# A change to a kernel

A Trainium2 kernel in Tile. Each change is traced through the code before it is run; then its result is given, and at the end why.

## The inputs

From the reference program:

~~~python
D_MODEL = 1024
BATCH = 1
SEQ = 512
DEPTH = 1
ATTN_HEADS = 8
ATTN_HEAD_DIM = 64
ATTN_WIDTH = ATTN_HEADS * ATTN_HEAD_DIM
KV_RANK = 256
IDX_HEADS = 8
IDX_DIM = 64
TOPK_MAX = 256
ATTN_QBLOCK = 64
N_BUCKETS = 32
MAX_DISTANCE = 128
SSM_HEADS = 16
SSM_HEAD_DIM = 64
SSM_INNER = SSM_HEADS * SSM_HEAD_DIM
SSM_GROUPS = 2
SSM_STATE = 128
CONV_WIDTH = 4
CONV_CH = SSM_INNER + 2 * SSM_GROUPS * SSM_STATE
SSD_CHUNK = 128
N_EXPERTS = 32
TOP_K = 4
D_EXPERT = D_MODEL
SWIGLU_LIMIT = 7.0
SWIGLU_ALPHA = 1.702
MOE_BLOCK = 128
EPS = 1e-6
SPLIT_SIZES = (ATTN_WIDTH, KV_RANK, IDX_HEADS * IDX_DIM, IDX_DIM, IDX_HEADS, SSM_INNER, CONV_CH, SSM_HEADS, 2 * D_MODEL)
D_IN = sum(SPLIT_SIZES)
kernel_name = 'hybrid_dsa_ssd_moe_adaln'
~~~

The reference program's inputs, by name, type and shape:

~~~text
x: float32 [1, 512, 1024]
c: float32 [1, 1024]
rel_bias: float32 [32, 8]
w_ada: float32 [1, 1024, 6144]
b_ada: float32 [1, 6144]
norm_mix: float32 [1, 1024]
norm_ffn: float32 [1, 1024]
w_in: float32 [1, 1024, 5976]
kv_norm: float32 [1, 256]
w_kv_up: float32 [1, 256, 1024]
q_norm: float32 [1, 64]
k_norm: float32 [1, 64]
idx_k_ln_w: float32 [1, 64]
idx_k_ln_b: float32 [1, 64]
w_attn_o: float32 [1, 512, 1024]
conv_w: float32 [1, 4, 1536]
conv_b: float32 [1, 1536]
dt_bias: float32 [1, 16]
a_log: float32 [1, 16]
d_skip: float32 [1, 16]
ssm_norm: float32 [1, 1024]
w_ssm_o: float32 [1, 1024, 1024]
w_out: float32 [1, 1024, 1024]
w_router: float32 [1, 1024, 32]
b_router: float32 [1, 32]
w_gu: float32 [1, 32, 1024, 2048]
b_gu: float32 [1, 32, 2048]
w_dn: float32 [1, 32, 1024, 1024]
b_dn: float32 [1, 32, 1024]
~~~

## The kernel

This version passes the check below. Parts that the changes do not touch are left out, as marked.

~~~python
import math
from contextlib import ExitStack
import numpy as np
import concourse.bacc as _bacc
import concourse.bass as bass
import concourse.tile as tile
from concourse import mybir
from concourse.bass_utils import run_bass_kernel_spmd
F32 = mybir.dt.float32
F32R = mybir.dt.float32r
BF = mybir.dt.bfloat16
I32 = mybir.dt.int32
U32 = mybir.dt.uint32
AF = mybir.ActivationFunctionType
OP = mybir.AluOpType
AX = mybir.AxisListType
PSUM = bass.MemoryType.PSUM
DRAM = bass.MemoryType.DRAM
P = 128
L = 512
NT = L // P
D = 1024
KD = D // P
NE = 32
FE = 1024
H = 8
HD = 64
EPS = 1e-6
NEG = -1e30
GONE = -3e38
XT_OFF = 127
ALPHA = 1.702
SILU7 = 7.0 * ALPHA / (1.0 + math.exp(-7.0 * ALPHA))
TBL = 640
SCRATCH = 4096
def _bucket(dist):
    n = np.maximum(dist, 0)
    nf = np.maximum(n, 1).astype(np.float32)
    large = 16 + (np.log(nf / np.float32(16)) / np.float32(math.log(8.0)) * np.float32(16)).astype(np.int32)
    return np.where(n < 16, n, np.minimum(large, 31))
def _pack(w, cols):
    k, n = w.shape
    return np.ascontiguousarray(
        w.reshape(k // P, P, n // cols, cols).transpose(2, 1, 0, 3)).reshape(n // cols, P, (k // P) * cols)
def _col(v):
    return np.ascontiguousarray(v.reshape(-1, P).T)
# ... lines 47 to 63 left out
def _layout(i):
# ... lines 65 to 74 left out
    gains = np.stack([np.tile(qn, 2), np.tile(kn, 2), np.tile(i["idx_k_ln_w"][0], 2), np.tile(i["idx_k_ln_b"][0], 2),
# ... lines 76 to 103 left out
def _bcast(ap_row, n):
    return bass.AP(tensor=ap_row.tensor, offset=ap_row.offset, ap=[[0, P], [1, n]])
class _Parts:
    def __init__(self, tiles, n):
        self.tiles, self.n = tiles, n
    def __getitem__(self, i):
        return self.tiles[i[1] // self.n][i[0], i[1] % self.n, i[2]]
def program(tc, A, dbg=None, upto=99):
    nc = tc.nc
    V, S, T, G = nc.vector, nc.scalar, nc.tensor, nc.gpsimd
# ... lines 114 to 116 left out
    with ctx:
        con = ctx.enter_context(tc.tile_pool(name="con", bufs=1))
        stm = ctx.enter_context(tc.tile_pool(name="stm", bufs=1))
        dr = ctx.enter_context(tc.tile_pool(name="dr", bufs=1, space=DRAM))
        cst = con.tile([P, 5 * P + 40], F32, name="cst")
# ... lines 122 to 128 left out
        cols = con.tile([P, 114], F32, name="cols")
# ... lines 130 to 132 left out
        identb = con.tile([P, P], BF, name="identb")
        V.tensor_copy(identb, ident)
        ones = con.tile([P, P], F32, name="ones")
        V.memset(ones, 1.0)
        aux = con.tile([P, NT, NE, 6], BF, name="aux")
        ranks = con.tile([P, 2, NT, NE], F32, name="ranks")
        rankm, gates = ranks[:, 0], ranks[:, 1]
        selr = con.tile([P, NE], F32R, name="selr")
        V.tensor_copy(selr, cst[:, 5 * P + 8:5 * P + 40])
        sel2 = con.tile([P, 2, NE], F32R, name="sel2")
# ... lines 143 to 145 left out
        h2d = dr.tile([L, D], F32, name="h2d")
        modd = dr.tile([4, D], F32, name="modd")
        def load(src, n=2048, pool=None):
            raw = (pool or stm).tile([P, 2048], F32, name="raw", tag="raw", bufs=RAW)
            nc.sync.dma_start(raw[:, 0:n], src)
            return raw
        def split(raw, n=2048, pin=False):
            hi = stm.tile([P, 2048], F32R, name="whi", tag="whi", bufs=HI)
            lo = stm.tile([P, 2048], F32R, name="wlo", tag="wlo", bufs=LO)
            S.activation(hi[:, 0:n], raw[:, 0:n], AF.Copy)
            i = V.tensor_tensor(lo[:, 0:n], raw[:, 0:n], hi[:, 0:n].bitcast(F32), op=OP.subtract)
            if pin:
                tc.keep_in_program_order(i)
            return hi, lo
        RAW, HI, LO, RAW2, HI2, R2, RAWP, EARLY = 2, 2, 2, 6, 2, 6, 1, 4
        NS, ZEND, LATE, XFIRST = (4, 13, (0, 2, 3, 2.5), True)
        SPLITS, PINS = (0, 0), False
        BGU = 4
        LPIN, HPIN = (False, False)
        PIECES = 4
        TAIL, CUT = 2, True
        WA = (0.1, 0.7, 0.9)
        WB_ = (0.5, 0.1, 0.3)
        WC = (0.3, 0.7, 0.7, 0.1)
        PIN = True
        ORDER = "L S s10 R s12 m s14 m s16 LT s20 c0 s22 K0 k0 s24 m K1 VT s26 c1 m k1 s30 Q0 s32 c2 m s34 c3 q0 s36 Q1 q1 m m c4 m c5 m"
        GATES = (1, 1, 0, 1, 0, 1, 1, 0, 1, 0, 1, 0, 0, 1, 0, 1)
        ATT = (4, 3)
        MIX = (1, 1, 0, 1, 0, 1, 1, 0, 1, 0, 1, 0)
        PS = {"mm": 2, "at": 2, "ac": 1, "ss": 2, "sy": 1}
        with ExitStack() as c1:
            W = c1.enter_context(tc.tile_pool(name="W", bufs=1))
            ps = c1.enter_context(tc.tile_pool(name="ps", bufs=2, space=PSUM))
            WB = ctx.enter_context(tc.tile_pool(name="WB", bufs=1, side="right"))
            c0 = ExitStack()
            WE = c0.enter_context(tc.tile_pool(name="WE", bufs=1, side="right"))
            def big(tag, shape, dt=F32):
                return (WE if tag in ("E", "V", "V2", "SC", "S8") else W).tile(shape, dt, name=f"b{tag}", tag=tag, bufs=1)
            def halves():
                return _Parts([WB.tile([P, 4, L], F32R, name=n, tag=n, bufs=1) for n in ("B0", "B1")], 4)
            def quarters():
                return _Parts([big(f"D{i}", [P, 2, L]) for i in range(4)], 2)
            def r2(shape=(P, 512), dt=F32, name="r2"):
                return W.tile(list(shape), dt, name=name, tag="r2", bufs=R2)
            def r4(shape=(P, 1024), dt=F32, name="r4"):
                return W.tile(list(shape), dt, name=name, tag="r4", bufs=2)
            def sm(shape, dt=F32, name="sm", bufs=2):
                return W.tile(list(shape), dt, name=name, tag=name, bufs=bufs)
            def pt(tag, shape=(P, 512), dt=F32):
                return ps.tile(list(shape), dt, name=tag, tag=tag, bufs=PS[tag])
            def rsqrt(a, n, name):
                y = sm([P, n], name=name + "y", bufs=1)
                t = sm([P, n], name=name + "t", bufs=1)
                V.tensor_scalar(y.bitcast(I32), a.bitcast(I32), 1, None, op0=OP.logical_shift_right)
                V.tensor_scalar(y.bitcast(I32), y.bitcast(I32), -1.0, float(0x5F3759DF), op0=OP.mult, op1=OP.add)
                for _ in range(3):
                    V.tensor_tensor(t, y, y, op=OP.mult)
                    V.scalar_tensor_tensor(t, t, -0.5, a, op0=OP.mult, op1=OP.mult)
                    V.scalar_tensor_tensor(y, t, 1.5, y, op0=OP.add, op1=OP.mult)
                return y
            def hilo(hi, lo, src, scale=None):
                if scale is None:
                    S.activation(hi, src, AF.Copy)
                    V.tensor_tensor(lo, src, hi.bitcast(F32), op=OP.subtract)
                else:
                    S.activation(hi, src, AF.Identity, bias=0.0, scale=scale)
                    V.scalar_tensor_tensor(lo, src, scale, hi.bitcast(F32), op0=OP.mult, op1=OP.subtract)
            def mac(acc, tiles):
                V.tensor_scalar(acc, part(tiles, 0), cond[:, 0:1], None, op0=OP.mult)
                for k in range(1, KD):
                    V.scalar_tensor_tensor(acc, part(tiles, k), cond[:, k:k + 1], acc, op0=OP.mult, op1=OP.add)
            def weave(*lists, at=None):
                steps = [((i + (at[n] if at else 0.5)) / len(ls), n, i) for n, ls in enumerate(lists) for i in range(len(ls))]
                for _, n, i in sorted(steps):
                    lists[n][i]()
            cmb = W.tile([P, P], BF, name="cmb")
            V.tensor_copy(cmb, cmask)
            def two(tag):
                t2 = big(tag, [P, 2, 2048])
                return [t2[:, 0]], [t2[:, 1]]
# ... lines 226 to 230 left out
            def ada_load(tiles, j):
                for i in range(2):
                    n = 2048 // len(tiles[i])
                    for h, tile_ in enumerate(tiles[i]):
                        nc.sync.dma_start(tile_, A["w_ada"][j + 4 * (1 - i)][:, h * n:(h + 1) * n])
                return tiles
            def part(tiles, k):
                n = KD // len(tiles)
                return tiles[k // n][:, (k % n) * 256:(k % n + 1) * 256]
# ... lines 240 to 245 left out
            heads = con.tile([P, 32], F32, name="heads")
            nc.scalar.dma_start(heads, _bcast(A["heads"], 32))
            rel = con.tile([32, 8], F32, name="rel")
# ... lines 249 to 251 left out
            cond = con.tile([P, KD], F32, name="cond")
# ... lines 253 to 268 left out
            mod1 = con.tile([P, 16], F32, name="mod1")
# ... lines 270 to 288 left out
            def modulate(j):
                for k in (2 * j, 2 * j + 1):
                    p = pt("at")
                    for t in range(NT):
                        T.transpose(p[:, t * P:(t + 1) * P], xs0[:, t, k * P:(k + 1) * P], ident)
                    S.activation(hT[0][:, k, :], p, AF.Identity, bias=mod1[:, k:k + 1], scale=mod1[:, 8 + k:9 + k])
                    f = r2()
                    S.activation(f, p, AF.Identity, bias=mod1[:, k:k + 1], scale=mod1[:, 8 + k:9 + k])
                    V.tensor_tensor(hT[1][:, k, :], f, hT[0][:, k, :].bitcast(F32), op=OP.subtract)
            def project(outs, ks):
                for k in ks:
                    for p, (wh, wl), step, c0, m in outs:
                        c = k * step + c0
                        T.matmul(p, wh[:, c:c + m], hT[0][:, k, :], start=(k == 0), stop=False)
                        T.matmul(p, wh[:, c:c + m], hT[1][:, k, :], start=False, stop=False)
                        T.matmul(p, wl[:, c:c + m], hT[0][:, k, :], start=False, stop=(k == KD - 1))
# ... lines 305 to 322 left out
            def tok(p, xT, t, w, cols_, nk=KD, c0=0, step=None):
                hi, lo = w
                step = step or cols_
                for k in range(nk):
                    a, b = xT[0][:, k, t * P:(t + 1) * P], xT[1][:, k, t * P:(t + 1) * P]
                    wh, wl = hi[:, k * step + c0:k * step + c0 + cols_], lo[:, k * step + c0:k * step + c0 + cols_]
                    T.matmul(p, a, wh, start=(k == 0), stop=False)
                    T.matmul(p, a, wl, start=False, stop=False)
                    T.matmul(p, b, wh, start=False, stop=(k == nk - 1))
            def chan(p, xT, w, c0, nk=KD, step=256):
                hi, lo = w
                for k in range(nk):
                    wh, wl = hi[:, k * step + c0:k * step + c0 + P], lo[:, k * step + c0:k * step + c0 + P]
                    T.matmul(p, wh, xT[0][:, k, :], start=(k == 0), stop=False)
                    T.matmul(p, wh, xT[1][:, k, :], start=False, stop=False)
                    T.matmul(p, wl, xT[0][:, k, :], start=False, stop=(k == nk - 1))
# ... lines 339 to 344 left out
            def advance():
                if loaded:
                    parted.append(split(loaded.pop(0)))
                if stream:
                    loaded.append(load(stream.pop(0)))
            def weights():
                advance()
                return parted.pop(0)
# ... lines 353 to 356 left out
            def px():
                turns[0] += 1
                return pt(("sy", "ac")[turns[0] % 2])
# ... lines 360 to 387 left out
            wi8 = W.tile([P, NT, 8], F32, name="wi8")
            V.tensor_scalar(wi8, s88[:, :, 64:72], 8 ** -0.5, None, op0=OP.mult)
            say("kiT", kiT, [P, L])
            tbd = dr.tile([H, TBL], F32, name="tbd")
            skd = dr.tile([H, P, TBL], F32, name="skd")
            def rel_table():
                row = r4((8, TBL))
                for c0 in (0, 320):
                    p = px()
                    T.matmul(p[0:8, 0:320], rel, hot[:, c0:c0 + 320], start=True, stop=True)
                    S.activation(row[:, c0:c0 + 320], p[0:8, 0:320], AF.Copy)
                nc.sync.dma_start(tbd, row)
                nc.sync.dma_start(skd, bass.AP(tensor=tbd.tensor, offset=tbd.offset, ap=[[TBL, H], [0, P], [1, TBL]]))
# ... lines 401 to 417 left out
            na = con.tile([P, 16], F32, name="na")
            dt_ = W.tile([P, NT, 16], F32, name="dt")
            acum, dec, expt = (W.tile([P, NT, 16], F32, name=n_) for n_ in ("acum", "dec", "expt"))
# ... lines 421 to 465 left out
            qk_gain = con.tile([P, 2], F32, name="qkg")
# ... lines 467 to 482 left out
            def latent_T(kvn):
                for k in range(2):
                    p = px()
                    for t in range(NT):
                        T.transpose(p[:, t * P:(t + 1) * P], kvn[:, t, k * P:(k + 1) * P], ident)
                    hilo(kvT[0][:, k, :], kvT[1][:, k, :], p, gain[:, 4 + k:5 + k])
# ... lines 489 to 503 left out
            def head_T(xq, which, b0):
                for b in range(2):
                    p2 = px()
                    for t in range(NT):
                        T.transpose(p2[:, t * P:(t + 1) * P], xq[:, t, b * P:(b + 1) * P], ident)
                    S.activation((qT if which == 0 else kT)[:, b0 + b, :], p2, AF.Identity, bias=0.0,
                                 scale=qk_gain[:, which:which + 1])
            cw = W.tile([P, 60], F32, name="cw")
# ... lines 512 to 547 left out
            def mod_load():
                ji = next(mods, None)
                if ji is not None:
                    raw = W.tile([P, 1024], F32, name="rawp", tag="rawp", bufs=RAWP)
                    (G if ji[0] else nc.sync).dma_start(raw, A["w_ada"][8 + ji[0]][:, ji[1] * 1024:(ji[1] + 1) * 1024])
                    arrived.append((*ji, raw))
# ... lines 554 to 566 left out
            def mod_row():
                j, acc = pending.pop(0)
                brow = sm([1, 256], name="brow", bufs=1)
                nc.sync.dma_start(brow, A["b_ada"][:, j * 256:(j + 1) * 256])
                p = pt("mm")
                T.matmul(p[0:1, 0:256], ones[:, 0:1], acc, start=True, stop=True)
                V.tensor_tensor(brow, p[0:1, 0:256], brow, op=OP.add)
                nc.sync.dma_start(modd[j // 4:j // 4 + 1, (j % 4) * 256:(j % 4 + 1) * 256], brow)
            def mod_step():
                if len(pending) > 1 and arrived[0][1] or pending and not arrived:
                    mod_row()
                if arrived:
                    mod_mac(*arrived.pop(0))
                mod_load()
            mod_load()
            env = {}
            def value(k, f):
                env[k] = f()
            def kv0():
                env["w"] = weights()
                env["K0"] = head_norm(kvT, env["w"], 2, 0, 1024)
            def vals():
                for t in range(NT):
                    p = pt("ss")
                    tok(p, kvT, t, env["w"], 512, nk=2, c0=512, step=1024)
                    S.activation(vt[:, t, :], p, AF.Copy)
            acts = dict(L=lambda: value("kvn", latent), S=steps, R=rel_table, LT=lambda: latent_T(env["kvn"]), K0=kv0,
                        k0=lambda: head_T(env["K0"], 1, 0), K1=lambda: value("K1", lambda: head_norm(kvT, env["w"], 2, 256, 1024)),
                        VT=vals, k1=lambda: head_T(env["K1"], 1, 2),
# ... lines 596 to 606 left out
            def te(shape=(P, 512)):
                return WE.tile(list(shape), F32, name="te", tag="te", bufs=6)
            mask = WE.tile([P, 3, L], BF, name="mask")
            def top8(qt, i):
                n = (qt + 1) * P
                sc = score[:, qt - 1, 0:n]
                m8 = sm([P, 8], name=f"m8_{qt}")
                tc.keep_in_program_order(V.max(out=m8, in_=sc))
                V.match_replace(out=sc, in_to_replace=m8, in_values=sc, imm_value=GONE)
                if i == 15:
                    V.tensor_scalar(mask[:, qt - 1, 0:n], sc, -2e38, NEG, op0=OP.is_gt, op1=OP.mult)
            cmt = W.tile([P, P], BF, name="cmt")
# ... lines 619 to 636 left out
            def inner(g):
                p = pt("ss", (P, NT, P))
                for c in range(NT):
                    cs = slice(c * P, (c + 1) * P)
                    T.matmul(p[:, c, :], bT[:, g, cs], cT[:, g, cs], start=True, stop=True)
                cbs[g] = big("K", [P, NT, P])
                S.activation(cbs[g], p, AF.Copy)
# ... lines 644 to 660 left out
            def ssd_sum(i):
                g = i // 4
                two_ = [(h, slice((h % 2) * 64, (h % 2) * 64 + 64), *terms.pop(h)) for h in (2 * i, 2 * i + 1)]
                yp = pt("sy")
                for c in range(NT):
                    cs = slice(c * P, (c + 1) * P)
                    for h, r, lm, ca in two_:
                        T.matmul(yp[r, cs], xdt[:, c, h * 64:(h + 1) * 64], lm[:, c, :], start=True, stop=(c == 0))
                    for h, r, lm, ca in two_ if c else ():
                        T.matmul(yp[r, cs], sts[:, slot[g][c - 1], (h % 8) * 64:(h % 8 + 1) * 64],
                                 ca[:, (c - 1) * P:c * P], start=False, stop=True)
                V.scalar_tensor_tensor(yD[:, i, :], yD[:, i, :], dskip[:, i:i + 1], yp, op0=OP.mult, op1=OP.add)
            gd = dr.tile([8, P, 2, L], F32, name="gd")
            def gate_chunk(j):
                w = weights()
                stg = r4((P, 2, L))
                for b in range(2):
                    if GATES[2 * j + b]:
                        mod_step()
                    p = pt("mm")
                    chan(p, hT, w, b * P)
                    S.activation(stg[:, b, :], p, AF.Tanh, scale=0.5)
                nc.sync.dma_start(gd[j], stg)
# ... lines 684 to 700 left out
            def att_logits(qt, h0):
                n = (qt + 1) * P
                if h0 == 0:
                    atts[qt] = pt("ac"), sm([P, 8], name="den")
                pair = [(h, slice((h % 2) * 64, (h % 2) * 64 + 64), pt("at")) for h in (h0, h0 + 1)]
                for h, r, p in pair:
                    T.matmul(p[:, 0:n], qT[r, h // 2, qt * P:(qt + 1) * P], kT[r, h // 2, 0:n], start=True, stop=False)
                for h, r, p in pair:
                    T.matmul(p[:, 0:n], identb, mask[:, qt - 1, 0:n] if qt else cmb, start=False, stop=True)
                for h, r, p in pair:
                    weighed(qt, h, n, p)
            def weighed(qt, h, n, p):
                e = te()
                mx = sm([P, 1], name="mx", bufs=4)
                V.tensor_tensor_reduce(e[:, 0:n], p[:, 0:n], rel_b[h][:, L - n:L], 1.0, GONE, op0=OP.add, op1=OP.max,
                                       accum_out=mx)
                V.tensor_scalar(mx, mx, -1.0, None, op0=OP.mult)
                S.activation(e[:, 0:n], e[:, 0:n], AF.Exp, bias=mx, accum_out=atts[qt][1][:, h:h + 1])
                atts[qt, h] = e
# ... lines 720 to 738 left out
            def att_T(qt):
                p2 = pt("ss")
                for b in range(4):
                    T.transpose(p2[:, b * P:(b + 1) * P],
                                atall[:, qt, 2 * b:2 * b + 2, :].rearrange("p a b -> p (a b)"), ident)
                hilo(aT[:, 0, :, qt * P:(qt + 1) * P], aT[:, 1, :, qt * P:(qt + 1) * P],
                     p2.rearrange("p (b q) -> p b q", q=P))
# ... lines 746 to 763 left out
            def group_sums():
                p = pt("sy")
                for t in range(NT):
                    for g in range(2):
                        n = 2 * t + g
                        T.matmul(p[:, n:n + 1], sg[:, g, t * P:(t + 1) * P], ones[:, 0:1], start=True, stop=True)
                ssg = sm([P, 8], name="ssg", bufs=1)
                V.tensor_scalar(ssg, p[:, 0:8], 1.0 / 512, EPS, op0=OP.mult, op1=OP.add)
                sqs["r"] = rsqrt(ssg, 8, "rg")
            def group_scale(ct):
                g = ct // 4
                if ct % 4 == 0:
                    sqs["p"] = p = pt("sy")
                    for t in range(NT):
                        T.transpose(p[:, t * P:(t + 1) * P], sqs["r"][:, 2 * t + g:2 * t + g + 1].to_broadcast([P, P]), ident)
                yv = yD[:, ct, :]
                V.scalar_tensor_tensor(yv, yv, ssmn[:, ct:ct + 1], sqs["p"], op0=OP.mult, op1=OP.mult)
                S.activation(yhi[:, ct, :], yv, AF.Copy)
                V.tensor_tensor(ylo[:, ct, :], yv, yhi[:, ct, :].bitcast(F32), op=OP.subtract)
# ... lines 783 to 801 left out
            M1 = ctx.enter_context(tc.tile_pool(name="M1", bufs=1, side="right", reuse_waits="tile"))
# ... lines 803 to 812 left out
            def mload():
# ... lines 814 to 820 left out
                else:
# ... lines 822 to 825 left out
                    raw = pool.tile([P, 2048], F32, name=name, tag=name, bufs=n)
                    nc.sync.dma_start(raw, src)
                ahead.append(raw)
            def first_split(pin):
                turn[1] += 1
                raw = ahead.pop(0)
                hi = stm.tile([P, 2048], F32R, name="whi", tag="whi", bufs=HI)
                lo = stm.tile([P, 2048], F32R, name="wlo", tag="wlo", bufs=LO)
                n = 2048 // PIECES
                for c in range(0, 2048, n):
                    cs = slice(c, c + n)
                    S.activation(hi[:, cs], raw[:, cs], AF.Copy)
                    V.tensor_tensor(lo[:, cs], raw[:, cs], hi[:, cs].bitcast(F32), op=OP.subtract)
                return hi, lo
            def biases(pool, name, n, temp, queue=nc.sync):
                b = pool.tile([P, n // 2], F32R, name=name)
# ... lines 842 to 854 left out
            def shares():
                tc.keep_in_program_order(V.tensor_tensor(gates, og, mskb, op=OP.mult))
                gs = M1.tile([P, NT], F32, name="gs")
                V.tensor_reduce(gs, gates, axis=AX.X, op=OP.add)
                V.reciprocal(gs, gs)
                V.tensor_tensor(gates, gates, gs[:, :, None].to_broadcast([P, NT, NE]), op=OP.mult)
                V.tensor_copy(aux[:, :, :, 3], gates)
                V.tensor_tensor(og, gates, aux[:, :, :, 3], op=OP.subtract)
                V.tensor_copy(aux[:, :, :, 4], og)
                V.tensor_tensor(og, og, aux[:, :, :, 4], op=OP.subtract)
                V.tensor_copy(aux[:, :, :, 5], og)
                say("gates", gates, [P, NT, NE])
            def one_hot(pool, e):
                hot = pool.tile([P, NT, P], BF, name="hot", tag="hot", bufs=1 if pool is M1 else 2)
                tc.keep_in_program_order(
                    V.tensor_tensor(hot, iota[:, None, :].to_broadcast([P, NT, P]),
                                    rankm[:, :, e:e + 1].to_broadcast([P, NT, P]), op=OP.is_equal))
                return hot
# ... lines 873 to 897 left out
            half_ = con.tile([P, 1], F32, name="half")
# ... lines 899 to 940 left out
            brc = con.tile([NE, 1], F32, name="brc")
            nc.sync.dma_start(brc, A["b_r"].rearrange("a e -> e a"))
            bfc = con.tile([P, KD], F32, name="bfc")
# ... lines 944 to 947 left out
            og = M1.tile([P, NT, NE], F32, name="og")
            mx8 = con.tile([P, NT, 8], F32, name="mx8")
            crow = con.tile([P, NE], F32, name="crow")
            mskb = con.tile([P, NT, NE], BF, name="mskb")
# ... lines 952 to 963 left out
                def squared():
                    S.activation(r2((P, 256)), xm[:, t, js], AF.Square, accum_out=ssx[:, t, j:j + 1])
                    if j == 3:
                        G.dma_start(out[t * P:(t + 1) * P, :], xm[:, t, :])
                def turned():
                    p = pt("at")
                    for b in range(2):
                        T.transpose(p[:, b * P:(b + 1) * P], xa[:, b * P:(b + 1) * P], ident)
                    xT[0] = r2((P, 256))
                    S.activation(xT[0], p[:, 0:256], AF.Copy)
                def routed():
                    for b in range(2):
                        k = 2 * j + b
                        T.matmul(plg[t][0:NE, 0:P], wr[:, k, :], xT[0][:, b * P:(b + 1) * P],
                                 start=(k == 0), stop=(k == KD - 1))
                    if j == 3:
                        largest(t)
# ... lines 981 to 984 left out
            def turn_due(end=False):
                due.sort(key=lambda d: d[0])
                while due and (end or due[0][0] < item[0]):
                    due.pop(0)[1]()
# ... lines 989 to 1028 left out
            cc = con.tile([NE, 1], F32, name="cc")
# ... lines 1030 to 1033 left out
            trib, oneb = con.tile([P, P], BF, name="trib"), con.tile([P, P], BF, name="oneb")
# ... lines 1035 to 1041 left out
            for t in range(NT):
                xas[t] = r4() if t % 2 else W.tile([P, D], F32, name="rawp", tag="rawp", bufs=RAWP)
# ... lines 1044 to 1064 left out
            cnt = M1.tile([P, NE], F32, name="cnt")
# ... lines 1066 to 1071 left out
        def block_parts(M, mp, nbuf):
            def mt(shape, dt=F32, name="t", bufs=None):
                return M.tile(list(shape), dt, name=name, tag=name, bufs=bufs or nbuf)
            def picked(hots, name, bufs, c):
                n = len(hots)
                p = mp.tile([P, 512], F32, name=name, tag=name, bufs=bufs)[:, 0:3 * n].rearrange("p (e c) -> p e c", c=3)
                for i, (hot, aux_of) in enumerate(hots):
                    for t in range(NT):
                        T.matmul(p[:, i, :], hot[:, t, :], aux_of(t)[:, c:c + 3], start=(t == 0), stop=(t == NT - 1))
                return p.rearrange("p e c -> p c e")
            def slots(hots):
                n = len(hots)
                q = mt([P, 8, n], name="q", bufs=nbuf + 2)
                V.tensor_copy(q[:, 0:3, :], picked(hots, "mi", 1, 0))
                return rows_of(q, n)
            def rows_of(q, n):
                gi, si = mt([P, n], I32, name="gi", bufs=nbuf + 2), mt([P, n], I32, name="si", bufs=nbuf + 2)
                V.scalar_tensor_tensor(q[:, 6], q[:, 0], 128.0, q[:, 1], op0=OP.mult, op1=OP.add)
                V.tensor_copy(gi, q[:, 6])
                V.tensor_scalar(q[:, 7], q[:, 2], cm512, c512, op0=OP.mult, op1=OP.add)
                V.tensor_tensor(si, q[:, 6], q[:, 7], op=OP.add)
                return q, gi, si
            def share(hots, q):
                V.tensor_copy(q[:, 3:6, :], picked(hots, "dn", 2, 3))
                return share_of(q, len(hots))
            def share_of(q, n):
                gate = mt([P, n], name="gate", bufs=nbuf + 2)
                V.tensor_tensor(gate, q[:, 3], q[:, 4], op=OP.add)
                V.tensor_tensor(gate, gate, q[:, 5], op=OP.add)
                return gate
            def transposed(src, name, split_=True, b=None, into=None, scale=1.0):
                if into is None:
                    hi = mt([P, KD, P], F32R if split_ else F32, name=name + "h", bufs=nbuf)
                    lo = mt([P, KD, P], F32R, name=name + "l", bufs=nbuf) if split_ else None
                else:
                    hi, lo = into
                for b in range(2) if b is None else (b,):
                    p = mp.tile([P, 4, P], F32, name="tr", tag="tr", bufs=2)
                    for k in range(4):
                        T.transpose(p[:, k, :], src[:, (4 * b + k) * P:(4 * b + k + 1) * P], ident)
                    S.activation(hi[:, 4 * b:4 * b + 4, :], p, AF.Copy, scale=scale)
                    if split_ and scale == 1.0:
                        V.tensor_tensor(lo[:, 4 * b:4 * b + 4, :], p, hi[:, 4 * b:4 * b + 4, :].bitcast(F32),
                                        op=OP.subtract)
                    elif split_:
                        V.scalar_tensor_tensor(lo[:, 4 * b:4 * b + 4, :], p, scale,
                                               hi[:, 4 * b:4 * b + 4, :].bitcast(F32), op0=OP.mult, op1=OP.subtract)
                return hi, lo
            def gated(act, p):
                S.activation(act, p, AF.Silu, scale=ALPHA)
            def upped(u, p, act):
                V.tensor_scalar(u, p, 8.0, -6.0, op0=OP.min, op1=OP.max)
                V.scalar_tensor_tensor(act, act, SILU7, u, op0=OP.min, op1=OP.mult)
            def put(y, si, out=out):
                return G.indirect_dma_start(out=out, out_offset=bass.IndirectOffsetOnAxis(ap=si, axis=0), in_=y,
                                     in_offset=None, compute_op=OP.add)
            def all_picked(p, i, hot, aux_of):
                for t in range(NT):
                    T.matmul(p[:, i, :], hot[:, t, :], aux_of(t), start=(t == 0), stop=(t == NT - 1))
            def all_of(p, n):
                q = mt([P, 8, n], name="q", bufs=nbuf + 2)
                V.tensor_copy(q[:, 0:6, :], p.rearrange("p e c -> p c e"))
                q, gi, si = rows_of(q, n)
                return gi, si, share_of(q, n)
            return slots, share, transposed, gated, upped, put, all_picked, all_of
        with ExitStack() as c2:
            M = c2.enter_context(tc.tile_pool(name="M", bufs=1, reuse_waits="tile"))
            mp = c2.enter_context(tc.tile_pool(name="mp", bufs=1, space=PSUM, reuse_waits="tile"))
            def msplit(raw, pin=False):
                turn[1] += 1
                if (turn[1] - 1) % (HI + HI2) < HI:
                    pool, n_, n = stm, "w", (HI, LO)
                else:
                    pool, n_, n = M, "m", (HI2, HI2)
                hi = pool.tile([P, 2048], F32R, name=n_ + "hi", tag=n_ + "hi", bufs=n[0])
                lo = pool.tile([P, 2048], F32R, name=n_ + "lo", tag=n_ + "lo", bufs=n[1])
                step = 512 if turn[1] > 12 * NE - TAIL else 2048
                for c in range(0, 2048, step):
                    cs = slice(c, c + step)
                    S.activation(hi[:, cs], raw[:, cs], AF.Copy)
                    i = V.tensor_tensor(lo[:, cs], raw[:, cs], hi[:, cs].bitcast(F32), op=OP.subtract)
                    if pin or turn[1] <= EARLY:
                        tc.keep_in_program_order(i)
                return hi, lo
            def mt(shape, dt=F32, name="t", bufs=2):
                return M.tile(list(shape), dt, name=name, tag=name, bufs=bufs)
            def refill(pin=False):
                if ahead:
                    parted.append(msplit(ahead.pop(0), pin))
                mload()
            def weights():
                refill()
                return parted.pop(0)
            more, cum = (M1.tile([P, NE], F32, name=n_) for n_ in ("more", "cum"))
            nbt = M1.tile([P, 1], I32, name="nbt")
            for _ in range(RAW):
                mload()
            slots, share, transposed, gated, upped, put, all_picked, all_of = block_parts(M, mp, 2)
            def three(x, b, e, c0, tag, bufs):
                p = mp.tile([P, 512], F32, name=tag, tag=tag, bufs=bufs)
                if b is not None:
                    half, c = divmod(c0, b.shape[1])
                    T.matmul(p, sel2[:, half, e:e + 1].to_broadcast([P, P]), b[:, c:c + 512], start=True, stop=False)
                for i in range(2):
                    hi, lo = weights()
                    for k in range(4):
                        ws, kk = slice(k * 512, (k + 1) * 512), 4 * i + k
                        T.matmul(p, x[0][:, kk, :], hi[:, ws], start=(b is None and kk == 0), stop=False)
                        T.matmul(p, x[0][:, kk, :], lo[:, ws], start=False, stop=False)
                        T.matmul(p, x[1][:, kk, :], hi[:, ws], start=False, stop=(kk == KD - 1))
                return p
            groups = {0: [1, 2]}
            groups.update({e: list(range(e + 3, min(e + 7, NE))) for e in range(1, NE - 3, 4)})
            info = {}
            def route(es):
                hots = [(hot0 if e == 0 else one_hot(M, e), lambda t, e=e: aux[:, t, e, :]) for e in es]
                q, gi, si = slots(hots)
                for i, e in enumerate(es):
                    info[e] = gi[:, i:i + 1], si[:, i:i + 1], (hots, q, i)
            def gates_of(es):
                hots, q, _ = info[es[0]][2]
                gate = share(hots, q)
                for i, e in enumerate(es):
                    info[e] = *info[e][0:2], gate[:, i:i + 1]
            def gather(e):
                xg = mt([P, D], name="xg", bufs=2)
                G.indirect_dma_start(out=xg, out_offset=None, in_=h2d,
                                     in_offset=bass.IndirectOffsetOnAxis(ap=info[e][0], axis=0))
                return xg
            def down(e, aT, y, n):
                ns = slice(n * 512, (n + 1) * 512)
                p = three(aT, None, e, n * 512, "dn", 2)
                V.scalar_tensor_tensor(y[:, ns], p, info[e][2], gf[:, ns], op0=OP.mult, op1=OP.mult)
            spare = {}
            def sized(name):
                return spare[name].pop(0) if spare[name] else mt([P, D], name=name, bufs=2 if name == "y" else 1)
            def shared_biases():
                b = mt([P, KD, P], F32R, name="ah").rearrange("p k c -> p (k c)")
                raw = sized("y")
                for r in range(0, 96, 32):
                    G.dma_start(raw[r:r + 32, :], A["b_dn"])
                tc.keep_in_program_order(V.memset(raw[96:P, :], 0.0))
                S.activation(b, raw, AF.Copy)
                V.tensor_tensor(b[32:64, :], raw[32:64, :], b[32:64, :].bitcast(F32), op=OP.subtract)
                gg = mt([P, 2, NT, P], F32R, name="al")
                gc, gT = gg[:, 0].rearrange("p t (a e) -> p t a e", e=NE), gg[:, 1]
                V.memset(gc[:, :, 3, :].bitcast(F32), 0.0)
                for a in range(2):
                    V.tensor_copy(gc[:, :, a, :], gates)
                V.tensor_tensor(gc[:, :, 2, :], gates, gc[:, :, 0, :].bitcast(F32), op=OP.subtract)
                p = mp.tile([P, NT, P], F32, name="tr", tag="tr", bufs=2)
                for t in range(NT):
                    T.transpose(p[:, t, :], gg[:, 0, t, :].bitcast(F32), ident)
                S.activation(gT, p, AF.Copy)
                return gT, b
            def shared_down(t, gT, b):
                y = mt([P, D], name="xg", bufs=2) if t < 2 else sized("y")
                for n in range(2):
                    ns = slice(n * 512, (n + 1) * 512)
                    p = mp.tile([P, 512], F32, name="dn", tag="dn", bufs=2)
                    T.matmul(p, gT[:, t, :], b[:, ns], start=True, stop=True)
                    V.tensor_tensor(y[:, ns], p, gf[:, ns], op=OP.mult)
                G.dma_start(out[t * P:(t + 1) * P, :], y, accum_op=OP.add)
            route([0])
            xg = gather(0)
            gf = mt([P, D], name="gf", bufs=1)
            spare.update(act=[mt([P, FE], name="act", bufs=1)], y=[mt([P, D], name="y", bufs=2) for _ in range(2)])
            parted += [msplit(ahead.pop(0)) for _ in range(EARLY - sum(SPLITS))]
            tc.keep_in_program_order(G.dma_start(gf, _bcast(modd[3:4, :], D)))
            xT_next = transposed(xg, "x")
            def routed(es):
                p = mp.tile([P, 512], F32, name="mi", tag="mi", bufs=1)[:, 0:6 * len(es)].rearrange("p (e c) -> p e c", c=6)
                hots = {}
                def step(i):
                    if i > 1:
                        all_picked(p, i - 2, hots.pop(i - 2), lambda t: aux[:, t, es[i - 2], :])
                    if i < len(es):
                        hots[i] = one_hot(M, es[i])
                    elif i > len(es):
                        end()
                def end():
                    gi, si, gate = all_of(p, len(es))
                    for i, e in enumerate(es):
                        info[e] = gi[:, i:i + 1], si[:, i:i + 1], gate[:, i:i + 1]
                return [lambda i=i: step(i) for i in range(len(es) + 2)]
            xT = xT_next
            route(groups[0])
            xg = gather(1)
            act = sized("act")
            aT = None
            for f in range(2):
                fs = slice(f * 512, (f + 1) * 512)
                u = mt([P, 512], name="u", bufs=1)
                gated(act[:, fs], three(xT, bias["b_gu"], 0, f * 512, "gu", 3))
                if f:
                    for t in range(2):
                        shared_down(t, *shared)
                    xg = gather(2)
                if f == 0:
                    shares()
                    gates_of([0])
                    gates_of(groups[0])
                    for step in routed([3]):
                        step()
                upped(u, three(xT, bias["b_gu"], 0, FE + f * 512, "gu", 3), act[:, fs])
                if f == 0:
                    shared = shared_biases()
                    xT_next = transposed(xg, "x")
                else:
                    for t in range(2, NT):
                        shared_down(t, *shared)
                aT = transposed(act, "a", b=f, into=aT, scale=1.0 / ALPHA)
            few = mt([P, NE], name="few", bufs=1)
            def blocks_step(i):
                if i == 0:
                    V.tensor_scalar(more, cnt, 128.5, None, op0=OP.is_gt)
                elif i < 3:
                    V.tensor_scalar(few, cnt, 128.0 * i + 128.5, None, op0=OP.is_gt)
                    V.tensor_tensor(more, more, few, op=OP.add)
                elif i == 3:
                    V.tensor_copy(cum, more)
                elif i < 9:
                    d = 1 << (i - 4)
                    V.tensor_copy(few, cum)
                    V.tensor_tensor(cum[:, d:], few[:, d:], few[:, 0:NE - d], op=OP.add)
                else:
                    V.tensor_copy(nbt, cum[:, NE - 1:NE])
            def chunk(p, x, i, start):
                hi, lo = parted.pop(0)
                for k in range(4):
                    ws, kk = slice(k * 512, (k + 1) * 512), 4 * i + k
                    T.matmul(p, x[0][:, kk, :], hi[:, ws], start=(start and kk == 0), stop=False)
                    T.matmul(p, x[0][:, kk, :], lo[:, ws], start=False, stop=False)
                    T.matmul(p, x[1][:, kk, :], hi[:, ws], start=False, stop=(kk == KD - 1))
            def group(x, e, c0, take, mid=None):
                if c0 is None:
                    p = mp.tile([P, 512], F32, name="dn", tag="dn", bufs=2)
                else:
                    p = mp.tile([P, 512], F32, name="gu", tag="gu", bufs=3)
                    b = bias["b_gu"]
                    half, c = divmod(c0, b.shape[1])
                    T.matmul(p, sel2[:, half, e:e + 1].to_broadcast([P, P]), b[:, c:c + 512], start=True, stop=False)
                for i in range(2):
                    chunk(p, x, i, c0 is None)
                    if i:
                        take(p)
                    refill()
                    if mid and not i:
                        mid()
            routing, extra, added = [], [], []
            def hot_step():
                for todo in (routing, extra):
                    if todo:
                        todo.pop(0)()
            box, ahead_x = [aT], [xT_next]
            with tc.manual_schedule(engines={mybir.EngineType.PE, mybir.EngineType.DVE, mybir.EngineType.Activation}):
                for e in range(1, NE + 1):
                    prev, xT, box = box[0], ahead_x[0], [None]
                    if e < NE:
                        act = sized("act")
                        ahead_x[0] = None
                    y = None
                    if e in groups:
                        routing += routed(groups[e])
                    if e == 2:
                        extra += [lambda i=i: blocks_step(i) for i in range(10)]
                    split_put = e >= NE - 1
                    if split_put:
                        halves_ = mt([P, 2], I32, name="halves")
                        for f in range(2):
                            V.tensor_scalar(halves_[:, f:f + 1], info[e - 1][1], 2.0, float(f), op0=OP.mult, op1=OP.add)
                    for f in range(2):
                        fs = slice(f * 512, (f + 1) * 512)
                        if e < NE:
                            group(xT, e, f * 512, lambda p: gated(act[:, fs], p))
                            hot_step()
                            u = mt([P, 512], name="u", bufs=1)
                            group(xT, e, FE + f * 512, lambda p: upped(u, p, act[:, fs]))
                            hot_step()
                        if f == 0:
                            y = sized("y")
                        if e < NE:
                            def mid():
                                if e + 1 < NE:
                                    ahead_x[0] = transposed(xg, "x", b=f, into=ahead_x[0])
                                box[0] = transposed(act, "a", b=f, into=box[0], scale=1.0 / ALPHA)
                        group(prev, e - 1, None, lambda p: V.scalar_tensor_tensor(
                            y[:, fs], p, info[e - 1][2], gf[:, fs], op0=OP.mult, op1=OP.mult), mid if e < NE else None)
                        hot_step()
                        if split_put:
                            added.append(put(y[:, fs], halves_[:, f:f + 1], out.rearrange("r (h c) -> (r h) c", h=2)).ins)
                        if f and e + 2 < NE:
                            xg = gather(e + 2)
                    if not split_put:
                        put(y, info[e - 1][1])
                tc.declare_no_dep(added[3], added[2], reason="disjoint halves of the rows")
                tc.add_manual_dep(added[3], added[1].name, mybir.DependencyInfo(
                    mybir.DependencyClass.Sync, mybir.DependencyReason.DATA), reason="rows of the expert before")
        with ExitStack() as c3:
            O = c3.enter_context(tc.tile_pool(name="O", bufs=1))
            op = c3.enter_context(tc.tile_pool(name="op", bufs=1, space=PSUM))
            def ot(shape, dt=F32, name="t"):
                return O.tile(list(shape), dt, name=name, tag=name, bufs=1)
            slots, share, transposed, gated, upped, put, all_picked, all_of = block_parts(O, op, 1)
            bc = ot([P, 1], name="bc")
            V.memset(bc, 0.0)
            nb = nc.values_load(nbt[0:1, 0:1], min_val=0, max_val=12)
            with tc.For_i(0, nb):
                gf = ot([P, D], name="ogf")
                nc.sync.dma_start(gf, _bcast(modd[3:4, :], D))
                ob = ot([32, 2 * FE], name="obgu")
                nc.sync.dma_start(ob, A["b_gu"])
                V.tensor_scalar(ob[:, FE:], ob[:, FE:], 1.0, None, op0=OP.add)
                le, ev, sel = ot([P, NE], name="le"), ot([P, 4], name="ev"), ot([P, NE], name="sel")
                V.tensor_scalar(le, cum, bc, None, op0=OP.is_le)
                V.tensor_reduce(ev[:, 0:1], le, axis=AX.X, op=OP.add)
                V.tensor_tensor(le, le, more, op=OP.mult)
                V.tensor_reduce(ev[:, 1:2], le, axis=AX.X, op=OP.add)
                V.tensor_tensor(ev[:, 2:3], bc, ev[:, 1:2], op=OP.subtract)
                V.tensor_scalar(ev[:, 2:3], ev[:, 2:3], 1.0, 128.0, op0=OP.add, op1=OP.mult)
                V.tensor_scalar(ev[:, 3:4], ev[:, 0:1], 1.0, None, op0=OP.add)
                V.tensor_scalar(sel, iota[:, 0:NE], ev[:, 3:4], None, op0=OP.is_equal)
                sb = sel[:, None, :].to_broadcast([P, NT, NE])
                tm = ot([P, NT, NE], name="tm")
                rk = ot([P, NT, 1], name="rk")
                gt = ot([P, NT, 1], name="gt")
                V.tensor_tensor(tm, rankm, sb, op=OP.mult)
                V.tensor_reduce(rk[:, :, 0], tm, axis=AX.X, op=OP.add)
                V.tensor_scalar(rk[:, :, 0], rk[:, :, 0], ev[:, 2:3], None, op0=OP.subtract)
                V.tensor_tensor(tm, gates, sb, op=OP.mult)
                V.tensor_reduce(gt[:, :, 0], tm, axis=AX.X, op=OP.add)
                ax = ot([P, NT, 6], BF, name="ax")
                V.tensor_copy(ax[:, :, 0:3], aux[:, :, 0, 0:3])
                for i in range(3):
                    V.tensor_copy(ax[:, :, 3 + i], gt[:, :, 0])
                    if i < 2:
                        V.tensor_tensor(gt[:, :, 0], gt[:, :, 0], ax[:, :, 3 + i], op=OP.subtract)
                hot = ot([P, NT, P], BF, name="hot")
                V.tensor_tensor(hot, iota[:, None, :].to_broadcast([P, NT, P]), rk.to_broadcast([P, NT, P]),
                                op=OP.is_equal)
                hots = [(hot, lambda t: ax[:, t, :])]
                q, gi, si = slots(hots)
                gate = share(hots, q)
                xg = ot([P, D], name="xg")
                G.indirect_dma_start(out=xg, out_offset=None, in_=h2d,
                                     in_offset=bass.IndirectOffsetOnAxis(ap=gi[:, 0:1], axis=0))
                xT, _ = transposed(xg, "x", False)
                eh = ot([32, 1], name="eh")
                V.tensor_tensor(eh, cst[0:32, 5 * P + 3:5 * P + 4], ev[0:32, 0:1], op=OP.is_equal)
                def wide(src, per, c):
                    row = O.tile([P, 1], I32, name="row", tag="row", bufs=2)
                    V.tensor_scalar(ev[:, 3:4], ev[:, 0:1], float(per * P), float(c * P), op0=OP.mult, op1=OP.add)
                    V.tensor_tensor(row, ev[:, 3:4], cst[:, 5 * P:5 * P + 1], op=OP.add)
                    raw = O.tile([P, 2048], F32, name="oraw", tag="oraw", bufs=4)
                    G.indirect_dma_start(out=raw, out_offset=None, in_=src,
                                         in_offset=bass.IndirectOffsetOnAxis(ap=row[:, :1], axis=0))
                    return raw
                def four(p, x, src, per, c, b, c0):
                    if b is not None:
                        T.matmul(p, eh.to_broadcast([32, P]), b[:, c0:c0 + 512], start=True, stop=False)
                    for i in range(2):
                        w = wide(src.rearrange("c p n -> (c p) n"), per, c + i)
                        for k in range(4):
                            kk = 4 * i + k
                            T.matmul(p, x[:, kk, :], w[:, k * 512:(k + 1) * 512], start=(b is None and kk == 0),
                                     stop=(kk == KD - 1))
                act = ot([P, FE], name="act")
                for f in range(2):
                    fs = slice(f * 512, (f + 1) * 512)
                    u = ot([P, 512], name="u")
                    pg, pu = (op.tile([P, 512], F32, name="gu", tag="gu", bufs=2) for _ in range(2))
                    four(pg, xT, A["w_gu"], 8, 4 * f, ob, f * 512)
                    gated(act[:, fs], pg)
                    four(pu, xT, A["w_gu"], 8, 4 * f + 2, ob, FE + f * 512)
                    upped(u, pu, act[:, fs])
                aT, _ = transposed(act, "a", False, scale=1.0 / ALPHA)
                y = ot([P, D], name="y")
                for n in range(2):
                    p = op.tile([P, 512], F32, name="dn", tag="dn", bufs=2)
                    four(p, aT, A["w_dn"], 4, 2 * n, None, n * 512)
                    ns = slice(n * 512, (n + 1) * 512)
                    V.scalar_tensor_tensor(y[:, ns], p, gate, gf[:, ns], op0=OP.mult, op1=OP.mult)
                put(y, si)
                V.tensor_scalar(bc, bc, 1.0, None, op0=OP.add)
_INS = [("cst", (128, 680)), ("hot", (32, 640)), ("x", (512, 1024)), ("cols", (128, 114)), ("rel", (32, 8)),
# ... lines 1457 to 1460 left out
def kernel(**inputs):
    arrays = _layout({k: np.asarray(v) for k, v in inputs.items()})
    nc = _bacc.Bacc("TRN2", target_bir_lowering=False, num_devices=1, dynamic_dma_scratch_size=SCRATCH)
    aps = {n: nc.dram_tensor(f"in_{n}_dram", s, F32, kind="ExternalInput").ap() for n, s in _INS}
    aps["out_0"] = nc.dram_tensor("out_0_dram", (L + P, D), F32, kind="ExternalOutput").ap()
    with tile.TileContext(nc) as tc:
        program(tc, aps)
    r = run_bass_kernel_spmd(nc, [{f"in_{n}_dram": arrays[n] for n, _ in _INS}], core_ids=[0])
    return r.results[0]["out_0_dram"][:L].reshape(1, L, D)
~~~

## The check

Each version is built for the chip and then run in the instruction-level simulator with its race detector on. The run must end, and the outputs must be finite and agree with the reference within bounds. A version can fail by a data race, a semaphore race, a deadlock, NaN or inf, wrong values, a read of memory that it has not written, or a refusal by the build. The simulator fills memory that was never written with NaN and refuses most reads of bytes that still belong to an earlier tile. Tile gives a tile its slot at its first write; tiles of one tag take their slots in the order in which the code first writes them, while other ready work may be reordered; a deadlock over slots is found when the kernel is built.

## Change 1, to the kernel above

~~~diff
--- before.py
+++ after.py
@@ -1225,7 +1225,7 @@
                 S.activation(gT, p, AF.Copy)
                 return gT, b
             def shared_down(t, gT, b):
-                y = mt([P, D], name="xg", bufs=2) if t < 2 else sized("y")
+                y = mt([P, D], name="xg", bufs=2) if t == 0 else sized("y")
                 for n in range(2):
                     ns = slice(n * 512, (n + 1) * 512)
                     p = mp.tile([P, 512], F32, name="dn", tag="dn", bufs=2)
@@ -1264,9 +1264,7 @@
                 u = mt([P, 512], name="u", bufs=1)
                 gated(act[:, fs], three(xT, bias["b_gu"], 0, f * 512, "gu", 3))
                 if f:
-                    for t in range(2):
-                        shared_down(t, *shared)
-                    xg = gather(2)
+                    shared_down(1, *shared)
                 if f == 0:
                     shares()
                     gates_of([0])
@@ -1277,9 +1275,10 @@
                 if f == 0:
                     shared = shared_biases()
                     xT_next = transposed(xg, "x")
+                    shared_down(0, *shared)
+                    xg = gather(2)
                 else:
-                    for t in range(2, NT):
-                        shared_down(t, *shared)
+                    shared_down(2, *shared)
                 aT = transposed(act, "a", b=f, into=aT, scale=1.0 / ALPHA)
             few = mt([P, NE], name="few", bufs=1)
             def blocks_step(i):
@@ -1345,6 +1344,8 @@
                         if e < NE:
                             group(xT, e, f * 512, lambda p: gated(act[:, fs], p))
                             hot_step()
+                            if (e, f) == (2, 0):
+                                shared_down(3, *shared)
                             u = mt([P, 512], name="u", bufs=1)
                             group(xT, e, FE + f * 512, lambda p: upped(u, p, act[:, fs]))
                             hot_step()
~~~

### Trace

1. The hunks, in order.
   - `shared_down`: `y` takes tag "xg" only for t == 0; t = 1, 2, 3 use `sized("y")`.
   - Expert 0, f = 1, after the first `gated`: rows 0 and 1 and `gather(2)` become `shared_down(1)`.
   - Expert 0, f = 0: `shared_down(0)` and `gather(2)` are added after `xT_next`. In f = 1 only `shared_down(2)` is left.
   - Expert loop: at (2, 0), between the two "gu" groups, `shared_down(3, *shared)` is added. It reads `gT` (tag "al") and `b` (tag "ah") and uses a "dn" bank and a "y" tile.

2. Does tag "xg" (bufs=2) still turn over? First writes are gather(0), gather(1), row 0, gather(2). Row 0 takes the slot of gather(0), whose reader was the first `transposed(xg, "x")`. gather(2) takes the slot of gather(1), whose readers are the transposes in `xT_next = transposed(xg, "x")`, printed just before. `info[2]` exists, because `route(groups[0])` covers [1, 2]. This closes.

3. Does tag "y" (bufs=2) turn over? `spare["y"]` holds two tiles. `raw = sized("y")` in `shared_biases` takes the first, row 1 the second, and row 2 makes a third, in the slot of `raw`, last read by `V.tensor_tensor(b[32:64, :], raw[32:64, :], ...)`. Expert loop e = 1 makes a fourth, row 3 a fifth, e = 2 a sixth. Each is freed by its DMA on the GpSimd queue. Nothing here needs a later tile.

4. Is the accumulation into `out` still ordered? Row 3's `G.dma_start(... accum_op=OP.add)` now follows `put(y, info[0][1])`, which scatters into the same DRAM tensor. The Trainium skill's DMA page says an accumulate beside another access loses data unless the completion semaphore is waited for. Both are issued through Tile, which tracks accesses to `out` and makes the waits; the only `declare_no_dep` names `added[3]` and `added[2]`. This closes.

5. How long do `gT` and `b` live? `b = mt([P, KD, P], F32R, name="ah")` and `gg = mt([P, 2, NT, P], F32R, name="al")` use the default bufs=2. `transposed(act, "a", ...)` makes `name + "h"` and `name + "l"`, again "ah" and "al", with bufs=nbuf, and `block_parts(M, mp, 2)` gives 2. So the two sets share two slots per tag.

6. The tiles of "ah" in order: #1 is `b`, in expert 0 at f = 0. #2 is expert 0's `aT`, first written at the end of that f = 0. #3 is expert 1's `box[0]`, first written by `mid` at e = 1, f = 0. "al" runs the same way.
   - Before the change the last reader of #1 was `shared_down(3)` in expert 0, f = 1, ahead of #3.
   - Now its last reader is the matmul `T.matmul(p, gT[:, t, :], b[:, ns], ...)` at e = 2, f = 0.

7. Can #3 get a slot another way? #2 is `prev` for all of e = 1: `group(prev, e - 1, None, ...)` reads it at f = 0 and f = 1. `mid` runs after chunk 0 of the f = 0 call. At that point both slots have readers still to come in program order.

8. Can those readers run ahead of the write of #3? The loop is inside `tc.manual_schedule` for PE, DVE and Activation, so these engines follow the written order.
   - Activation's write `S.activation(hi[:, 4 * b:4 * b + 4, :], p, AF.Copy, scale=scale)` for #3 waits for a slot, and everything later on Activation waits behind it.
   - To finish with #2, PE needs chunk 1 of this group, then two chunks each of two "gu" groups and the f = 1 "dn" group: 7 chunks.
   - Each chunk pops a pair split by Activation. The split tiles have HI + HI2 = 2 + 2 = 4 slots in all, so at most four pairs are ready; the fifth needs a split queued behind the stalled write.
   - Freeing #1 is further off: its matmul also follows the first e = 2 group, whose `xT` and weights come after that stall.

9. Are the banks of "dn" a further fault? Row 3 takes two "dn" tiles (bufs=2), each read by its own `V.tensor_tensor(y[:, ns], p, gf[:, ns], ...)`. Those turn over. The left-out `mload` only supplies raw weights and cannot free "ah".

10. The cycle is closed: the write of #3 waits for the release of #1 or #2, those releases wait for later PE work, and that work waits for Activation instructions behind the write. It follows from slot counts and program order on every run, so it comes before any question of values. The forecast is a deadlock over the slots of "ah"/"al", found at the build.

Verdict before the run: it deadlocks (chance of passing: 4 in 100).

### Result

The version deadlocked.

~~~text
DeadlockException: Deadlock detected!
Tile B1_5995 (needed by I-5996, InstDMACopy from kernel.py::827) is waiting for a slot of tag 'B1' (without tag= or offset=, a tile's tag is its name) of pool 'WB' (bufs=1); all of that tag's slots are held by B1_5728.
Tile raw_6018 (needed by I-6019, InstDMACopy from kernel.py::150) is waiting for a slot of tag 'raw' (without tag= or offset=, a tile's tag is its name) of pool 'stm' (bufs=2); all of that tag's slots are held by raw_5782, raw_5801.
Tile ah_5877 (needed by I-5884, InstActivation from kernel.py::1112) is waiting for a slot of tag 'ah' (without tag= or offset=, a tile's tag is its name) of pool 'M' (bufs=2); all of that tag's slots are held by ah_5602, ah_5648.
Tile raw2_6094 (needed by I-6095, InstDMACopy from kernel.py::827) is waiting for a slot of tag 'raw2' (without tag= or offset=, a tile's tag is its name) of pool 'M1' (bufs=6); all of that tag's slots are held by raw2_5824, raw2_5844, raw2_5866, raw2_5903, raw2_5929, raw2_5948.
Tile B0_6244 (needed by I-6245, InstDMACopy from kernel.py::827) is waiting for a slot of tag 'B0' (without tag= or offset=, a tile's tag is its name) of pool 'WB' (bufs=1); all of that tag's slots are held by B0_5975.
If the tiles on a line above must be live at the same time, raise bufs= for their tag or give some of them another tag.
  line 1467, in kernel: with tile.TileContext(nc) as tc:
~~~

## Trying a fix

Steps 6 to 8 found this: ah_5602 is `b`, ah_5648 is expert 0's `aT`, and ah_5877 is expert 1's `box[0]`, whose first write is I-5884. Row 3 at (2, 0) reads `b` too late; it must precede `mid` at (1, 0).

~~~diff
--- before.py
+++ after.py
@@ -1345,5 +1345,5 @@
                             group(xT, e, f * 512, lambda p: gated(act[:, fs], p))
                             hot_step()
-                            if (e, f) == (2, 0):
+                            if (e, f) == (1, 0):
                                 shared_down(3, *shared)
                             u = mt([P, 512], name="u", bufs=1)
~~~

Row 3's matmuls now precede `mid` at e = 1, f = 0, so the slots of `b` and `gT` are released before the third "ah" and "al" tiles are written. No tile is added. Row 3's "y" takes row 1's slot, freed by its DMA, and its accumulate again precedes the first `put`. The remaining risk is a second fault in rows 0 to 2 that the deadlock hid. Chance of passing: 88 in 100.

The patched version passed the check.

The run confirms that row 3 before `mid` at (1, 0) lets the build and check pass; no chip ran the patched version. The patch cures the fault and gives up one expert's delay of row 3. "it must precede `mid`" is too strong: separate tags or a third slot for "ah" and "al" would also break the wait, if space allows. After the second "gu" group would be another place.

## Why change 1 failed

"ah" has bufs=2, so a third tile needs the release of one of the earlier two. The count comes from the default of `mt` and from `block_parts(M, mp, 2)`, and `tc.manual_schedule` keeps the stalled write ahead of the Activation splits that the slot-releasing matmuls need. Before the change all four rows were summed within expert 0, so `b` had its last read ahead of expert 1's `mid`.

On a chip. The build stops while the instructions are being ordered, so no program exists and nothing reaches a chip.

The trace in hindsight. The forecast was right. Steps 6 to 8 decided it, and they hold. The recount agrees: 1 + 2 + 2 + 2 = 7 chunks against 2 + 2 = 4 split pairs, and row 3 is the fifth "y" tile of the failing version. The result settles that the builder stops at the "ah" write; it names "ah" and not "al", whose write reads the "ah" tile and so was not reached. The doubts closed in steps 2, 3 and 9, on "xg", "y" and the "dn" banks, show no second fault: the patched version keeps rows 0 to 2 as the change placed them and passes. Its row 3 comes ahead of the first `put`, so the order argued in step 4 was not put to the test, and neither were the "y" and "dn" turnovers that steps 3 and 9 argued for row 3 at (2, 0). Step 9 mentions the left-out `mload`, but nothing rests on it.

To carry over. When a reader of a long-lived tile is moved later, list every later tile of its tag, including those made under a built name such as `name + "h"`, and check that the moved read does not wait for the first write that needs its slot. Keeping the read ahead of that write is one way to ensure this.
